# A change to a kernel

A Trainium2 kernel in raw Bass. Each change is traced through the code before it is run; then its result is given, and at the end why.

## The inputs

From the reference program:

~~~python
D_MODEL = 1024
BATCH = 1
SEQ = 256
DEPTH = 2
N_MIXERS = 2
N_RWKV_LAYERS = (DEPTH + 1) // 2
N_GMLP_LAYERS = DEPTH // 2
N_MEM = 256
RWKV_HEAD = 64
RWKV_HEADS = D_MODEL // RWKV_HEAD
LORA_DECAY = 64
LORA_AAA = 64
LORA_GATE = 160
GN_EPS = 64e-5
GMLP_CHUNK = 128
GMLP_WIDTH = 2 * D_MODEL
GMLP_GROUP_DIM = 128
GMLP_GROUPS = GMLP_WIDTH // GMLP_GROUP_DIM
XATTN_HEADS = 4
XATTN_HEAD_DIM = D_MODEL // XATTN_HEADS
D_FF = 2816
RMS_EPS = 1e-6
N_A_LAYERS = DEPTH // 2
N_B_LAYERS = DEPTH - N_A_LAYERS
A_HEADS = 8
A_KEY_DIM = 128
A_VAL_DIM = D_MODEL // A_HEADS
A_FORGET_DIM = A_HEADS * A_KEY_DIM
A_VAL_WIDTH = A_HEADS * A_VAL_DIM
A_IN_WIDTH = 2 * A_FORGET_DIM + 2 * A_VAL_WIDTH
A_CHUNK = 64
B_WINDOWS = (128, 512, 2048)
B_DILATIONS = (1, 4, 16)
B_GROUPS = 3
B_HEADS = 16
B_HEAD_DIM = D_MODEL // B_HEADS
B_QKV_WIDTH = B_GROUPS * B_HEADS * B_HEAD_DIM
B_BLOCK = 128
NUM_BUCKETS = 32
MAX_DISTANCE = 2048
EPS = 1e-6
_drawn_inputs = setup_inputs
def setup_inputs(seed=0):
    out = dict(first_inputs(seed))
    for name, value in second_inputs(seed + 1).items():
        if name != "x":
            out[name + "_2"] = value
    return out
def setup_inputs(seed=0):
    import zlib
    import numpy as np
    out = dict(_drawn_inputs(seed))
    spreads = {}
    factors = {'mem_norm': 4.624,
     'xattn_norm': 7.285,
     'rwkv_w1': 3.633,
     'rwkv_w2': 3.595,
     'rwkv_k_k': 2.846,
     'rwkv_ln_b': 6.795,
     'gmlp_v_norm': 5.664,
     'k_gain_2': 4.108,
     'b_q_gain_2': 3.857}
    for name, (base, spread) in spreads.items():
        noise = np.random.default_rng([zlib.crc32(name.encode()), seed]).standard_normal(out[name].shape)
        drawn = base * np.exp(spread * noise) if base else spread * noise
        out[name] = __import__('jax').numpy.asarray(drawn.astype(out[name].dtype))
    for name, factor in factors.items():
        out[name] = (out[name] * factor).astype(out[name].dtype)
    return out
~~~

## The kernel

This version passes the check below. Parts that the changes do not touch are left out, as marked.

~~~python
from contextlib import ExitStack
import math
import numpy as np
import concourse.bass as bass
from concourse import mybir
F32 = mybir.dt.float32
F32R = mybir.dt.float32r
I32 = mybir.dt.int32
ALU = mybir.AluOpType
ACT = mybir.ActivationFunctionType
AX = mybir.AxisListType
P = 128
T = 256
D = 1024
NC = D // P
F = 2816
FC = F // P
RING = 4
WIDE = FC // 2
# ... lines 20 to 28 left out
    def wait(self, eng, label):
        eng.wait_ge(self.sem, self.counts.get(label, 1))
class Stage:
    def __init__(self, name, tiles, per_tile, width):
        self.name, self.tiles, self.per_tile, self.width = name, tiles, per_tile, width
        self.slabs = tiles * per_tile
        self.iters = self.slabs // RING
        assert self.slabs % RING == 0
def pack_columns(names_and_widths):
    at, out = 0, {}
    for name, width in names_and_widths:
# ... lines 40 to 50 left out
COL, N_COLS = pack_columns(VECTORS)
# ... lines 52 to 54 left out
GROUPS = 3
# ... lines 56 to 93 left out
def plan(blocks):
    st = []
# ... lines 96 to 121 left out
    base, row = 0, {8: 0, WIDE: 0}
    for s in out:
        s.base, s.row = base, row[s.width]
# ... lines 125 to 131 left out
GAIN_OF = {"ffn0": "ffn1_norm0", "rwkv": "mix_norm0", "xattn0": "xattn_norm0", "ffn1": "ffn2_norm0",
# ... lines 133 to 135 left out
UNSPLIT = ("final_norm", "mix_norm0")
def run(eng, stage, body, between=None):
# ... lines 138 to 153 left out
class Resources:
    def __init__(self, nc, ctx, io, counts):
# ... lines 156 to 161 left out
        self.hi = sb("hi", [P, RING, WIDE * P], F32R)
        self.lo = sb("lo", [P, RING, WIDE * P], F32R)
# ... lines 164 to 172 left out
        self.base = -(-nc.sbuf_base // 64) * 64
# ... lines 174 to 190 left out
        self.bank = [ctx.enter_context(nc.psum_tensor(f"bank{b}", [P, 512], F32)) for b in range(8)]
# ... lines 192 to 194 left out
        self.lo_ready = sem("lo_ready")
        self.slab_used = sem("slab_used")
        self.banks_freed = sem("banks_freed")
# ... lines 198 to 215 left out
        self.act_done = Steps(sem("mixer_activations"), counts.setdefault("mixer_activations", {}))
        self.dve_done = Steps(sem("mixer_vectors"), counts.setdefault("mixer_vectors", {}))
        self.pool_done = Steps(sem("mixer_pool"), counts.setdefault("mixer_pool", {}))
        self.loads_before = 0
    def at(self, name, offset, shape, dt=F32):
# ... lines 221 to 226 left out
    def v1(self, name, c):
# ... lines 228 to 230 left out
class Shared:
# ... lines 232 to 238 left out
    def act_hi(self, act, s, q, width, turn):
        k, w = self.k, width * P
        if not width:
            return
        act.wait_ge(k.landed[q], 16 * (turn + 1))
        if not (isinstance(s, int) and s < RING):
            act.wait_ge(k.slab_used, s - (RING - 1))
        act.activation(k.hi[:, q, :w], k.raw[:, q, :w], ACT.Copy).then_inc(k.hi_ready, 1)
    def dve_lo(self, dve, s, q, width):
        k = self.k
        if not width:
            return
        w = width * P
        dve.wait_ge(k.hi_ready, s + 1)
        dve.tensor_tensor(k.lo[:, q, :w], k.raw[:, q, :w], k.hi[:, q, :w].bitcast(F32),
                          ALU.subtract).then_inc(k.lo_ready, 1)
    def sp_stage(self, sp, st):
        k = self.k
        src, w = (k.io["w8"], 8 * P) if st.width == 8 else (k.io["w11"], WIDE * P)
        def body(i, _):
            for q in range(RING):
                s = st.base + RING * i + q
                if not (isinstance(s, int) and s < RING):
                    sp.wait_ge(k.lo_ready, s - (RING - 1))
                sp.dma_start(k.raw[:, q, :w], src[bass.ds(st.row + RING * i + q, 1), :, :].rearrange(
                    "a p w -> p (a w)")).then_inc(k.landed[q], 16)
        first = 1 if st.base == 0 else 0
# ... lines 266 to 275 left out
    def pe_slab(self, pe, s, bank, moving, ready=None, chunks=range(NC), first=True, whole=True, spare=3):
        k, q = self.k, s % RING
        pe.wait_ge(k.lo_ready, s + 1)
        pe.wait_ge(k.banks_freed, RING + s + 1 - spare)
        out = bank[:, :T]
        for kc in chunks:
            if ready:
                ready(kc)
            xh, xl = moving(kc)
            wh, wl = (w[:, q, kc * P:(kc + 1) * P] for w in (k.hi, k.lo))
            last = kc == NC - 1
            pe.matmul(out, wh, xh, start=first and kc == 0, stop=False)
            pe.matmul(out, wh, xl, start=False, stop=False)
            mm = pe.matmul(out, wl, xh, start=False, stop=last)
        if whole:
            mm.then_inc(k.slab_used, 1)
    def keys_hi(self, act, c):
        k = self.k
        act.activation(k.Kh[:, c, :], k.X[:, c, :], ACT.Copy, scale=k.v1("kv_norm", c)).then_inc(k.kv_hi, 1)
    def keys_lo(self, dve, c):
        k = self.k
        dve.wait_ge(k.kv_hi, c + 1)
        dve.scalar_tensor_tensor(k.Kl[:, c, :], k.X[:, c, :], k.v1("kv_norm", c), k.Kh[:, c, :].bitcast(F32),
                                 ALU.mult, ALU.subtract).then_inc(k.kv_lo, 1)
    def act_stage(self, act, st, follow=None, between=None):
        k = self.k
        def body(i, ahead):
            for q in range(RING):
                if follow:
# ... lines 305 to 311 stand in the diff
                if chunks.start and middle:
                    middle()
                for q in range(2):
                    s, last = st.base + q, chunks.stop == st.width
                    if not last:
                        pe.wait_ge(k.lo_ready, s + 1)
                        pe.wait_ge(k.banks_freed, s + 1)
                    for kc in chunks:
                        ready(0, kc)
                        xh, xl = moving(0, kc)
                        wh, wl = (w[:, q, kc * P:(kc + 1) * P] for w in (k.hi, k.lo))
                        pe.matmul(k.bank[q][:, :T], wh, xh, start=kc == 0, stop=False)
                        pe.matmul(k.bank[q][:, :T], wh, xl, start=False, stop=False)
                        mm = pe.matmul(k.bank[q][:, :T], wl, xh, start=False, stop=last)
                    if last:
                        mm.then_inc(k.slab_used, 1)
        def body(i, skip=0):
            for q in range(skip, RING):
                s, kg = st.base + RING * i + q, q % st.per_tile
                pe.wait_ge(k.lo_ready, s + 1)
                if kg == 0:
                    pe.wait_ge(k.banks_freed, s + 1)
                out = k.bank[q - kg][:, :T]
                for kc in range(st.width):
                    if q < st.per_tile:
                        ready(kg, kc)
                    xh, xl = moving(kg, kc)
                    wh, wl = (w[:, q, kc * P:(kc + 1) * P] for w in (k.hi, k.lo))
                    first, last = kg == kc == 0, kg == st.per_tile - 1 and kc == st.width - 1
                    pe.matmul(out, wh, xh, start=first, stop=False)
# ... lines 342 to 352 stand in the diff
        elif after_first:
            first_pair(None if late else after_first)
            body(0, 2)
            if late:
                after_first()
            with pe.Fori(1, st.iters) as i:
                body(i)
        else:
            with pe.Fori(0, st.iters) as i:
                body(i)
    def pe_first_stage(self, pe, st, late=False):
        self.split_n["pe"] += NC
        self.pe_stage_h(pe, st, lambda: self.norm(pe, "pe"), late)
    def pe_stage_h(self, pe, st, after_first=None, late=False, rest=False):
        k, n = self.k, self.split_n["pe"] - NC
        self.pe_stage(pe, st, lambda kg, kc: (k.Hh[:, kc, :], k.Hl[:, kc, :]),
                      lambda kg, kc: pe.wait_ge(k.h_lo, n + kc + 1), after_first=after_first, late=late, rest=rest)
    def dve_project(self, dve, st, dest, scaled=True, before=None, between=None):
        k = self.k
        if scaled:
            dve.wait_ge(k.rstd_ready, self.norm_n["dve"])
        def body(i, ahead):
            for q in range(RING):
                s = st.base + RING * i + q
                dve.wait_ge(k.slab_used, s + 1)
                if before:
                    before(i, q)
                if scaled:
                    ins = dve.tensor_tensor(dest(i, q), k.bank[q][:, :T], k.R[:], ALU.mult)
                else:
                    ins = dve.tensor_copy(dest(i, q), k.bank[q][:, :T])
                ins.then_inc(k.banks_freed, 1)
                self.dve_lo(dve, s + RING, q, ahead)
        run(dve, st, body, between)
    def prep(self, eng, e, src, gain, c, split=True, square=True, wait=None):
        k = self.k
        ns, nq = self.split_n[e] + c, self.square_n[e] + c
        if e == "act":
            if wait:
                wait(c)
            if split:
                eng.activation(k.Hh[:, c, :], src[:, c, :], ACT.Copy, scale=k.v1(gain, c)).then_inc(k.h_hi, 1)
# ... lines 395 to 413 left out
    def prep_all(self, eng, e, src, gain, split=True, square=True, wait=None):
        for c in range(NC):
            self.prep(eng, e, src, gain, c, split, square, wait)
        self.prepped(e, split, square)
    def prepped(self, e, split=True, square=True):
        self.split_n[e] += NC * split
        self.square_n[e] += NC * square
    def act_resid(self, act, st, gain, keys=False):
        k, split = self.k, gain not in UNSPLIT
        for c in range(NC):
# ... lines 424 to 426 left out
            if gain:
                self.prep(act, "act", k.X, gain, c, split,
                          wait=lambda _: act.wait_ge(k.banks_freed, RING + s + st.per_tile))
# ... lines 430 to 437 left out
    def dve_resid(self, dve, st, coef, gain, keys=False):
        k, split = self.k, gain not in UNSPLIT
        late = st.per_tile == 1
        def prepare(c):
            dve.wait_ge(k.banks_freed, RING + st.base + (c + 1) * st.per_tile)
            self.prep(dve, "dve", k.X, gain, c, split)
        for c in range(NC):
            s = st.base + c * st.per_tile
            dve.wait_ge(k.slab_used, s + st.per_tile)
            dve.scalar_tensor_tensor(k.X[:, c, :], k.bank[s % RING][:, :T], coef, k.X[:, c, :],
                                     ALU.mult, ALU.add).then_inc(k.banks_freed, st.per_tile)
# ... lines 449 to 486 left out
class FeedForward:
    def __init__(self, sh, name, order, nxt, keys_next=False, keys_now=False):
        self.sh, self.k, self.n, self.next_gain = sh, sh.k, order, nxt
        self.keys_next, self.keys_now = keys_next, keys_now
        self.st_in, self.st_out = sh.stage[f"ffn_in{name[3]}"], sh.stage[f"ffn_out{name[3]}"]
    def pe(self, pe):
        sh, k = self.sh, self.k
        sh.pe_first_stage(pe, self.st_in, late=self.n == 0)
        done = 2 + FC * self.n
        sh.pe_stage(pe, self.st_out,
                    lambda kg, kc: (k.Ah[:, kg * WIDE + kc, :], k.Al[:, kg * WIDE + kc, :]),
                    lambda kg, kc: pe.wait_ge(k.al_ready, done + WIDE * kg + kc + 1))
    def act(self, act):
        sh, k, st = self.sh, self.k, self.st_in
# ... lines 501 to 503 left out
        def body(i, ahead):
            for j in range(2):
                m, s = 2 * i + j, st.base + RING * i + 2 * j
                g = FC * self.n + m
                turn = st.base // RING + i + 1
                act.wait_ge(k.gate_scaled, g + 1)
                act.wait_ge(k.a_ready, g + 1)
                act.activation(k.sgate[:, j, :], k.gate[:, j, :], ACT.Silu).then_inc(k.silu_done, 1)
                sh.act_hi(act, s + RING, 2 * j, ahead, turn)
                sh.act_hi(act, s + 1 + RING, 2 * j + 1, ahead, turn)
                act.wait_ge(k.a_ready, g + 3)
                act.activation(k.Ah[:, bass.ds(m, 1), :].rearrange("p a t -> p (a t)"), k.act32[:, j, :],
                               ACT.Copy).then_inc(k.ah_ready, 1)
        run(act, st, body)
        sh.act_resid(act, self.st_out, self.next_gain, self.keys_next)
    def dve(self, dve):
        sh, k, st = self.sh, self.k, self.st_in
# ... lines 521 to 525 left out
        def body(i, ahead):
            for j in range(2):
                m, s = 2 * i + j, st.base + RING * i + 2 * j
                g = FC * self.n + m
                dve.wait_ge(k.slab_used, s + 1)
                dve.wait_ge(k.silu_done, g + 1)
                dve.tensor_tensor(k.gate[:, j, :], k.bank[2 * j][:, :T], k.R[:], ALU.mult).then_inc(k.gate_scaled, 1)
                sh.dve_lo(dve, s + RING, 2 * j, ahead)
                dve.wait_ge(k.slab_used, s + 2)
                dve.wait_ge(k.a_ready, g + 1)
                dve.tensor_tensor(k.up[:, j, :], k.bank[2 * j + 1][:, :T], k.R[:], ALU.mult).then_inc(k.banks_freed, 2)
                dve.wait_ge(k.silu_done, g + 3)
                dve.wait_ge(k.banks_freed, RING + s + 2)
                dve.wait_ge(k.al_ready, g + 1)
                dve.tensor_tensor(k.act32[:, j, :], k.sgate[:, j, :], k.up[:, j, :], ALU.mult).then_inc(k.a_ready, 1)
                sh.dve_lo(dve, s + 1 + RING, 2 * j + 1, ahead)
                dve.wait_ge(k.ah_ready, g + 1)
                dve.wait_ge(k.a_ready, g + 3)
                dve.tensor_tensor(k.Al[:, bass.ds(m, 1), :].rearrange("p a t -> p (a t)"), k.act32[:, j, :],
                                  k.Ah[:, bass.ds(m, 1), :].rearrange("p a t -> p (a t)").bitcast(F32),
                                  ALU.subtract).then_inc(k.al_ready, 1)
        run(dve, st, body)
        sh.dve_resid(dve, self.st_out, 0.5, self.next_gain, self.keys_next)
class Memory:
    def __init__(self, sh):
        self.sh, self.k, self.st = sh, sh.k, sh.stage["mem_kv"]
# ... lines 552 to 554 left out
    def pe_half(self, pe, i):
        sh, k, n = self.sh, self.k, self.sh.split_n["pe"]
        s, half = i // 2, i % 2
        sh.pe_slab(pe, self.st.base + s, k.bank[s], lambda kc: (k.Hh[:, kc, :], k.Hl[:, kc, :]),
                   (lambda kc: pe.wait_ge(k.h_lo, n + kc + 1)) if s == 0 else None, chunks=range(4 * half, 4 * half + 4),
                   first=half == 0, whole=half == 1, spare=RING)
    def pe_rest(self, pe):
        sh = self.sh
        sh.split_n["pe"] += NC
        sh.pe_stage_h(pe, self.st, rest=True)
    def pe_values(self, pe):
        k = self.k
        for b in range(4):
            pe.wait_ge(k.banks_freed, RING + self.st.base + NC + 2 * b + 2)
            for j in range(4):
                c, half = 2 * b + j // 2, j % 2
                ins = pe.transpose(k.bank[4 + b][:, j * P:(j + 1) * P], self.VT[:, c, half * P:(half + 1) * P], k.ident)
            k.pe_done.done(ins, f"mem.vt{b}")
# ... lines 573 to 580 left out
        st = self.st
        self.sh.act_hi(act, st.base + s + RING, s % RING, st.width if s + RING < st.slabs else st.ahead, (st.base + s) // RING + 1)
    def dve_slab(self, dve, s):
        sh, k, st = self.sh, self.k, self.st
        at, q = st.base + s, s % RING
# ... lines 586 to 588 left out
        dve.wait_ge(k.slab_used, at + 1)
        dve.tensor_tensor(out, k.bank[q][:, :T], k.R[:], ALU.mult).then_inc(k.banks_freed, 1)
# ... lines 591 to 598 left out
class CrossAttention:
    HEADS, DH = 4, 256
    def __init__(self, sh, name, nxt):
        self.sh, self.k, self.name, self.next_gain = sh, sh.k, name, nxt
# ... lines 603 to 610 left out
        self.st = k.at(n + "st", a + 32 * KB, [P, 4, 4, 2])
    def pe(self, pe):
        sh, k, n = self.sh, self.k, self.name
        sh.pe_first_stage(pe, self.sq)
        def scores(h):
            pe.wait_ge(k.banks_freed, RING + self.sq.base + 2 * h + 2)
            if h == 0:
                pe.wait_ge(k.rstd_ready, sh.norm_n["pe"])
                k.act_done.wait(pe, "mem.v3")
# ... lines 620 to 656 left out
        sh, k, n = self.sh, self.k, self.name
# ... lines 658 to 681 left out
        sh, k, n = self.sh, self.k, self.name
# ... lines 683 to 709 left out
class GatedMlp:
    G = 16
    def __init__(self, sh, name, nxt):
        self.sh, self.k, self.next_gain = sh, sh.k, nxt
# ... lines 714 to 716 left out
        self.U, self.V = self.UV[:, :self.G, :], self.UV[:, self.G:, :]
# ... lines 718 to 731 left out
        sh, k, G = self.sh, self.k, self.G
# ... lines 733 to 763 left out
        sh, k, st = self.sh, self.k, self.uv
# ... lines 765 to 788 left out
    def dve(self, dve):
        sh, k, st = self.sh, self.k, self.uv
# ... lines 791 to 802 left out
        for b in range(8):
            k.pe_done.wait(dve, f"g.sv{b}")
            ps = k.bank[4 + b % 4][:].rearrange("p (g c t) -> p g c t", g=2, c=2)
            bs = self.BS[:, 2 * b:2 * b + 2, :].unsqueeze(2).broadcast_to([P, 2, 2, P])
# ... lines 807 to 820 left out
        self.sh, self.k, self.next_gain = sh, sh.k, nxt
# ... lines 822 to 836 left out
class Hgrn2:
    H = 8
    def __init__(self, sh, name, nxt):
        self.sh, self.k, self.next_gain = sh, sh.k, nxt
# ... lines 841 to 843 left out
        self.Q, self.CUM, self.K, self.V, self.G = (big(n, a + 8 * KB * j) for j, n in enumerate(("Q", "CUM", "K", "V", "G")))
# ... lines 845 to 853 left out
    def pe(self, pe):
        sh, k, H = self.sh, self.k, self.H
# ... lines 856 to 893 left out
        for b in range(4):
# ... lines 895 to 902 left out
            for j in range(2):
                h = 2 * b + j
                v0, v1 = self.VT[:, 0, h * P:(h + 1) * P], self.VT[:, 1, h * P:(h + 1) * P]
# ... lines 906 to 924 left out
    def act(self, act):
        sh, k, H = self.sh, self.k, self.H
# ... lines 927 to 931 left out
        def project(x, dst=None):
            st = sh.stage[f"hgrn_{x}"]
            def silu(i, q):
                act.wait_ge(k.banks_freed, RING + st.base + RING * i + q + 1)
                a = dst[:, bass.ds(RING * i + q, 1), :].rearrange("p a t -> p (a t)")
                act.activation(a, a, ACT.Silu).then_inc(k.proj_act, 1)
            sh.act_stage(act, st, silu if dst else None)
# ... lines 939 to 978 left out
    def dve(self, dve):
        sh, k, H, C = self.sh, self.k, self.H, self.C
# ... lines 981 to 994 left out
        def project(x, dst):
            sh.dve_project(dve, sh.stage[f"hgrn_{x}"],
                           lambda i, q: dst[:, bass.ds(RING * i + q, 1), :].rearrange("p a t -> p (a t)"))
# ... lines 998 to 1086 left out
class Dilated:
    ORDER = tuple((x, g) for x in "kqv" for g in range(GROUPS))
    def __init__(self, sh, name, nxt):
        self.sh, self.k, self.next_gain = sh, sh.k, nxt
        k, a = sh.k, sh.k.A0
        nc = k.nc
        self.base = sh.stage["dil_k0"].base
        self.so = sh.stage["dil_o"]
        self.K = [k.at(f"dK{z}", a + 3 * z * KB, [P, GROUPS, T]) for z in range(2)]
# ... lines 1096 to 1103 left out
        self.st = k.at("dst", a + 37 * KB, [P, 4, 2, 2])
# ... lines 1105 to 1124 left out
        sh, k = self.sh, self.k
# ... lines 1126 to 1130 left out
    def pe(self, pe):
        sh, k = self.sh, self.k
# ... lines 1133 to 1165 left out
        moving = lambda kc: (self.Oh[:, kc, :], self.Ol[:, kc, :])
        ready = lambda kc: k.dve_done.wait(pe, f"d.ol{kc}")
# ... lines 1168 to 1170 left out
        sh.pe_slab(pe, s, k.bank[0], moving, ready, chunks=range(last - 1), whole=False)
# ... lines 1172 to 1199 left out
    def pe_values(self, pe, c):
        k = self.k
        k.dve_done.wait(pe, f"d.v{c}")
        k.act_done.wait(pe, f"d.rq{c}")
        if c:
            k.dve_done.wait(pe, f"d.o{2 * c - 1}")
        if c >= 2:
            k.dve_done.wait(pe, f"d.ol{c - 2}")
        for half in range(2):
            for g in range(GROUPS):
                j = GROUPS * half + g
                out = k.bank[7][:, j * P:(j + 1) * P] if j < 4 else k.bank[3][:, (j - 4) * P:(j - 3) * P]
                ins = pe.transpose(out, self.VF[:, g, half * P:(half + 1) * P], k.ident)
        k.pe_done.done(ins, f"d.vt{c}")
# ... lines 1214 to 1250 left out
        for half in range(2):
# ... lines 1252 to 1257 left out
    def pe_heads(self, pe, c):
# ... lines 1259 to 1261 left out
        if c == NC - 1:
            k.dve_done.wait(pe, f"d.ol{c - 1}")
        for half in range(2):
# ... lines 1265 to 1267 left out
        sh, k = self.sh, self.k
# ... lines 1269 to 1340 left out
        k.act_done.done(act.activation(r, r, ACT.Exp, scale=-0.5), f"d.rq{c}")
    def act_values(self, act, c):
        k = self.k
        k.pe_done.wait(act, f"d.vt{c}")
        flat = self.VT[:].rearrange("p h g f -> p (h g f)")
# ... lines 1346 to 1350 left out
        for half in range(2):
# ... lines 1352 to 1368 left out
    def dve(self, dve):
        sh, k = self.sh, self.k
        d = lambda ins, label: k.dve_done.done(ins, label)
        kg, qg = (k.vec[:, COL[n]:COL[n] + GROUPS] for n in ("k_gain", "q_gain"))
        d(dve.scalar_tensor_tensor(self.GG[:], kg, HEAD ** -0.5, qg, ALU.mult, ALU.mult), "d.gg")
        for c in range(NC):
            z = c % 2
            for i, (x, g) in enumerate(self.ORDER):
# ... lines 1377 to 1379 left out
                dve.wait_ge(k.slab_used, s + 1)
# ... lines 1381 to 1387 left out
                ins.then_inc(k.banks_freed, 1)
                if g == GROUPS - 1:
                    dve.wait_ge(k.banks_freed, RING + s + 1)
# ... lines 1391 to 1433 left out
        for half in range(2):
# ... lines 1435 to 1444 left out
        for half in range(2):
# ... lines 1446 to 1453 left out
class Rwkv7:
# ... lines 1455 to 1457 left out
        self.sh, self.k, self.next_gain = sh, sh.k, nxt
        k = sh.k
        self.st = {x: sh.stage[f"rwkv_{x}"] for x in "rkvo"}
# ... lines 1461 to 1463 left out
        self.split = {"r": (big("Sah", 16, F32R), big("Sal", 24, F32R)), "v": (big("Sbh", 32, F32R), big("Sbl", 40, F32R))}
# ... lines 1465 to 1467 left out
        self.R, self.K, self.V, self.SIG, self.A, self.G = (big(n, kb) for n, kb in
            (("R", 72), ("K", 80), ("V", 48), ("SIG", 88), ("A", 96), ("G", 56)))
# ... lines 1470 to 1506 left out
    def pe(self, pe):
        sh, k, st = self.sh, self.k, self.st
        sh.norm(pe, "pe")
# ... lines 1510 to 1516 stand in the diff
        k.dve_done.wait(pe, "r.xw1")
# ... lines 1518 to 1524 left out
        for x, bank, cols in (("g", 7, slice(0, 128)), ("h", 4, slice(128, 160))):
# ... lines 1526 to 1543 left out
        for pair in range(4):
            n = 8 + pair
            k.act_done.wait(pe, f"r.l2{n - 4}")
            for j in range(2):
                out, f = k.bank[4 + pair][:, j * T:(j + 1) * T], slice((2 * pair + j) * P, (2 * pair + j + 1) * P)
# ... lines 1549 to 1561 stand in the diff
        sh.memory.pe_values(pe)
        sh.pe_stage(pe, st["o"], lambda kg, kc: (self.Oh[:, kc, :], self.Ol[:, kc, :]),
                    lambda kg, kc: k.dve_done.wait(pe, f"r.ol{kc}"))
    def pe_round(self, pe, n):
        steps = {}
        if 0 <= n < NC:
            steps.update(self.pe_invert(pe, n))
        if 0 <= n - 1 < NC:
            steps.update(self.pe_after(pe, n - 1))
# ... lines 1571 to 1585 stand in the diff
            if i == 0:
                k.dve_done.wait(pe, f"r.ct5{c}")
            if i == 4:
                k.act_done.wait(pe, f"r.x1{c}")
# ... lines 1590 to 1592 left out
            if i == 5:
                k.dve_done.wait(pe, f"r.gt{c}")
# ... lines 1595 to 1602 left out
    def pe_key_norm(self, pe, p):
        k = self.k
        k.act_done.wait(pe, f"r.sq{p}")
        if p >= 2:
            k.dve_done.wait(pe, f"r.g2a{p - 2}")
        elif p:
            k.dve_done.wait(pe, "r.max0")
        else:
            k.act_done.wait(pe, "r.l211")
        k.pe_done.done(pe.matmul(k.bank[7][:, :T], k.head_ones, self.SQ[:], start=True, stop=True), f"r.rb{p}")
    def pe_finish(self, pe, o):
        k = self.k
        def mean():
            k.act_done.wait(pe, f"r.y{o}")
            k.dve_done.wait(pe, f"r.ys{o}")
            if o + 2 < NC:
                k.dve_done.wait(pe, f"r.g1b{o + 2}")
# ... lines 1620 to 1622 left out
        def bs():
            k.dve_done.wait(pe, f"r.bp{o}")
            if o + 2 < NC:
                k.act_done.wait(pe, f"r.t1{o + 2}")
            k.pe_done.done(pe.matmul(k.bank[5][:, :T], k.head_ones, self.BP[:], start=True, stop=True), f"r.bs{o}")
        def var():
            k.act_done.wait(pe, f"r.ysq{o}")
            k.dve_done.wait(pe, f"r.ht{o}")
            k.pe_done.done(pe.matmul(k.bank[6][:, :T], k.head_ones, self.YSQ[:], start=True, stop=True), f"r.var{o}")
        return {"mean": mean, "bs": bs, "var": var}
    def pe_before(self, pe, c):
        k, z, AR = self.k, c % 2, self.ar(c)
        def l():
            if c >= 2:
                k.act_done.wait(pe, f"r.x1{c - 2}")
                k.act_done.wait(pe, f"r.y{c - 2}")
            else:
# ... lines 1640 to 1645 stand in the diff
                    ins = pe.matmul(k.bank[(2, 7)[e]][self.rows(i), hf * CHUNK:(hf + 1) * CHUNK], AR[f, hf, 0, i * CHUNK:(i + 1) * CHUNK],
                                    self.bk(c, 0)[f, at:at + CHUNK], start=True, stop=True, skip_group_check=True)
            k.pe_done.done(ins, f"r.l{c}")
        def gram(kind, banks, label):
            for hf in range(2):
                for e in range(2):
                    f = self.rows(e)
                    ins = pe.matmul(k.bank[banks[e]][:, hf * T:(hf + 1) * T], self.bk(c, kind)[f, hf * P:(hf + 1) * P],
                                    AR[f, hf, :, :].rearrange("p k t -> p (k t)"), start=True, stop=True)
# ... lines 1655 to 1661 stand in the diff
                k.dve_done.wait(pe, f"r.gt{c - 2}")
            elif c:
                k.dve_done.wait(pe, "r.g1b0")
            gram(0, (3, 4), f"r.g1{c}")
        def t1():
            if c >= 2:
# ... lines 1668 to 1673 stand in the diff
            k.pe_done.done(ins, f"r.t1{c}")
        def t2():
            if c >= 2:
# ... lines 1677 to 1682 stand in the diff
                    ins = pe.transpose(k.bank[6][:, o:o + P], self.bk(c, kind)[:, hf * P:(hf + 1) * P], k.ident)
            k.pe_done.done(ins, f"r.t2{c}")
        def g2():
            k.dve_done.wait(pe, f"r.l{c}")
            gram(1, (7, 2), f"r.g2{c}")
        return {"l": l, "g1": g1, "t1": t1, "t2": t2, "g2": g2}
# ... lines 1689 to 1695 left out
    def pe_invert(self, pe, c):
        k, z = self.k, c % 2
        D, DT, LN = self.D[z], self.DT[z], self.LN[z]
        steps = {}
        for lv in range(1, self.LEVELS + 1):
            a, b = self.level_banks(c, lv)
            def tiles(out, left, right):
                for u in range(4):
                    for i in range(2):
                        ins = pe.matmul(out[self.rows(i), u * 32:(u + 1) * 32], left(u, i), right(u, i),
                                        start=True, stop=True, skip_group_check=True)
# ... lines 1707 to 1712 stand in the diff
                else:
                    k.dve_done.wait(pe, f"r.cd{lv - 1}{c}")
# ... lines 1715 to 1730 left out
    def pe_after(self, pe, c):
        k, z, AR = self.k, c % 2, self.ar(c)
        AX, VT, BKT, LN, MQ = self.AX[z], self.VT[z], self.BKT[z], self.LN[z], self.MQ[z]
        nxt = c + 1 < NC
        half_of = {0: (0, 0), 1: (0, 2), 2: (1, 1)}
        def x1():
            k.dve_done.wait(pe, f"r.g2b{c + 1 if nxt else c}")
            if not nxt:
                k.act_done.wait(pe, f"r.x1{c - 1}")
            k.act_done.wait(pe, f"r.t1{c}")
# ... lines 1741 to 1747 left out
        def w():
            if nxt:
                k.dve_done.wait(pe, f"r.g1a{c + 1}")
            else:
                k.act_done.wait(pe, f"r.w{c - 1}")
            k.act_done.wait(pe, f"r.x1{c}")
# ... lines 1754 to 1760 left out
        def gt():
            k.act_done.wait(pe, f"r.w{c}")
            k.act_done.wait(pe, f"r.t2{c}")
            k.dve_done.wait(pe, f"r.yc{c - 1}" if c else "r.g1b1")
# ... lines 1765 to 1770 left out
        def u_():
            if c:
                k.dve_done.wait(pe, f"r.bv{c - 1}")
# ... lines 1774 to 1783 left out
        def zj(j):
            k.dve_done.wait(pe, f"r.u{c}" if j == 1 else f"r.z1{c}")
# ... lines 1786 to 1789 left out
        def ys():
            k.dve_done.wait(pe, f"r.z2{c}")
# ... lines 1792 to 1797 left out
        def ht():
# ... lines 1799 to 1807 left out
        def y():
            if c + 3 < NC:
                k.dve_done.wait(pe, f"r.max{c + 3}")
            elif nxt:
                k.dve_done.wait(pe, f"r.g2a{c + 1}")
# ... lines 1813 to 1822 left out
    def act(self, act):
        sh, k, st = self.sh, self.k, self.st
# ... lines 1825 to 1835 left out
        def split(x, src):
# ... lines 1837 to 1851 left out
        for n in range(12):
# ... lines 1853 to 1859 left out
            else:
                dst, b = (self.SIG, "w0") if kind == "w" else (self.A, "a0")
                for j in range(2):
                    c = 2 * pair + j
                    d(act.activation(dst[:, c, :], k.bank[4 + n % 4][:, j * T:(j + 1) * T], ACT.Sigmoid, bias=k.v1(b, c)), f"r.l2{n}")
        split("v", self.XV)
        act.preload_act_table_set("natural_log_exp_and_others")
        def first_keys():
# ... lines 1868 to 1877 stand in the diff
        for s in range(2, sh.memory.st.slabs):
            sh.memory.act_slab(act, s)
        sh.memory.act_values(act)
        sh.act_resid(act, st["o"], self.next_gain)
    def act_keys(self, act, p):
# ... lines 1883 to 1886 left out
        d(act.activation(self.SQ[:], self.K[:, p, :], ACT.Square, scale=k.v1("k_k", p)), f"r.sq{p}")
        d(act.activation(self.KN[:], self.K[:, p, :], ACT.Copy, scale=k.v1("k_k", p)), f"r.kn{p}")
        d(act.activation(self.TA[:], self.A[:, p, :], ACT.Identity, bias=self.OMA[:, p:p + 1], scale=k.v1("k_a", p)), f"r.ta{p}")
        d(act.activation(self.NA[:], self.A[:, p, :], ACT.Copy, scale=-1.0), f"r.na{p}")
    def act_round(self, act, n):
        k = self.k
        d = lambda ins, label: k.act_done.done(ins, label)
# ... lines 1894 to 1899 stand in the diff
        if n == NC - 1:
            k.pool_done.wait(act, f"r.B{NC - 1}")
        splits(0, 1)
        if after:
            k.pe_done.wait(act, f"r.x1{a}")
            d(act.activation(self.AX[a % 2][:, 1], k.bank[2][:, :T].rearrange("p (u f) -> p u f", u=4), ACT.Copy), f"r.x1{a}")
        if post:
            k.dve_done.wait(act, f"r.yc{o}")
# ... lines 1908 to 1915 left out
        if pre:
# ... lines 1917 to 1921 left out
            k.dve_done.wait(act, f"r.max{p}")
            d(act.activation(self.SS[:], self.SS[:], ACT.Ln), f"r.lnk{p}")
# ... lines 1924 to 1929 stand in the diff
            k.act_done.wait(act, f"r.lny{o}")
            d(act.activation(self.RS[:], self.RS[:], ACT.Exp, scale=-0.5), f"r.rs{o}")
# ... lines 1932 to 1941 left out
        if before:
            z = b % 2
# ... lines 1944 to 1951 stand in the diff
        if before:
            k.pe_done.wait(act, f"r.t2{b}")
# ... lines 1954 to 1959 stand in the diff
            k.dve_done.done(ins, label)
        def dw(ins, label):
# ... lines 1962 to 1965 left out
        def mixed(x, j, dst):
            for c in range(NC):
                d(dve.scalar_tensor_tensor(dst[:, c, :], self.DX[:, c, :], k.v1(f"mu{j}", c), self.H[:, c, :], ALU.mult, ALU.add),
# ... lines 1969 to 1982 left out
        def low(x, src):
            for half in range(2):
                sl = slice(4 * half, 4 * half + 4)
                k.act_done.wait(dve, f"r.{x}hi{half}")
                d(dve.tensor_tensor(self.split[x][1][:, sl, :], src[:, sl, :], self.split[x][0][:, sl, :].bitcast(F32), ALU.subtract), f"r.{x}lo")
        flat = lambda t: (lambda i, q: t[:, bass.ds(RING * i + q, 1), :].rearrange("p a t -> p (a t)"))
# ... lines 1989 to 1995 left out
        sh.dve_project(dve, st["r"], flat(self.R), scaled=False)
# ... lines 1997 to 1999 left out
        k.act_done.wait(dve, "r.vhi0")
        low("v", self.XV)
# ... lines 2002 to 2010 stand in the diff
        sh.dve_resid(dve, st["o"], 1.0, self.next_gain)
    def dve_round(self, dve, n):
        steps = {}
        if 0 <= n < NC:
            steps.update(self.dve_invert(dve, n))
        if 0 <= n - 1 < NC:
            steps.update(self.dve_after(dve, n - 1))
        if 0 <= n + 1 < NC:
            steps.update(self.dve_before(dve, n + 1))
        if n + 2 < NC:
            steps.update(self.dve_keys(dve, n + 2))
        if 0 <= n - 2 < NC:
            steps.update(self.dve_finish(dve, n - 2))
        if 0 <= n - 3 < NC:
            steps["ol"] = lambda: self.dve_low(dve, n - 3)
        mem = self.sh.memory
        if n == NC - 1:
            k = self.k
            k.pool_done.wait(dve, f"r.B{n}")
# ... lines 2030 to 2037 stand in the diff
            self.sh.prepped("dve")
        if n == NC:
            self.sh.norm_exp(dve, "dve")
# ... lines 2041 to 2046 stand in the diff
            if p:
# ... lines 2048 to 2052 left out
        def largest():
            k.pe_done.wait(dve, f"r.rb{p}")
            k.dve_done.done(dve.tensor_scalar(self.SS[:], k.bank[7][:, :T], 1e-24, None, ALU.max), f"r.max{p}")
        def kn():
# ... lines 2057 to 2059 left out
    def dve_finish(self, dve, o):
        k = self.k
        def yc():
            k.pe_done.wait(dve, f"r.mean{o}")
            if o:
                k.dve_done.wait(dve, f"r.ol{o - 1}")
# ... lines 2066 to 2068 left out
        def bv():
            k.pe_done.wait(dve, f"r.bs{o}")
            k.dve_done.done(dve.tensor_tensor(self.BV[:], k.bank[5][:, :T], self.V[:, o, :], ALU.mult), f"r.bv{o}")
        def yn():
            k.act_done.wait(dve, f"r.rs{o}")
            k.dve_done.done(dve.scalar_tensor_tensor(self.YC[:], self.YC[:], k.v1("ln_w", o), self.RS[:], ALU.mult, ALU.mult), f"r.yn{o}")
        def total():
            k.dve_done.wait(dve, f"r.yn{o}")
# ... lines 2077 to 2082 left out
    def dve_before(self, dve, c):
# ... lines 2084 to 2090 left out
        def gram(kind, e, bank):
            def step():
# ... lines 2093 to 2101 left out
    def dve_invert(self, dve, c):
        k, z = self.k, c % 2
        steps = {}
# ... lines 2105 to 2124 left out
    def dve_after(self, dve, c):
        k = self.k
        def gt():
            k.pe_done.wait(dve, f"r.gt{c}")
# ... lines 2129 to 2140 left out
        def ht():
            k.pe_done.wait(dve, f"r.ht{c}")
            r = self.ar(c)[:, :, 1, :]
            k.dve_done.done(dve.tensor_tensor(r, r, k.bank[6][:, :T].rearrange("p (h t) -> p h t", h=2), ALU.add), f"r.ht{c}")
        def ys():
            k.pe_done.wait(dve, f"r.ys{c}")
# ... lines 2147 to 2150 left out
        def bp():
            if c:
                k.pe_done.wait(dve, f"r.bs{c - 1}")
# ... lines 2154 to 2156 left out
    def pool(self, pool):
        sh, k, st = self.sh, self.k, self.st
        d = lambda ins, label: k.pool_done.done(ins, label)
        k.dve_done.wait(pool, "r.vlo")
# ... lines 2161 to 2174 left out
    def pool_round(self, pool, n):
# ... lines 2176 to 2180 left out
        def chunks(t):
            return t.rearrange("p (h i t) -> p h i t", h=2, i=2)
        if p < NC:
# ... lines 2184 to 2187 left out
            if p >= 2:
                k.pe_done.wait(pool, f"r.t2{p - 2}")
            if p >= 5:
                k.dve_done.wait(pool, f"r.yc{p - 5}")
# ... lines 2192 to 2198 left out
        if 0 <= b < NC:
            z = b % 2
            ident4 = bcast(self.DIAG[:, 2, :], 4)
            k.dve_done.wait(pool, f"r.g1b{b}")
# ... lines 2203 to 2227 left out
def program(nc, io, blocks, counts):
    with ExitStack() as ctx:
        k = Resources(nc, ctx, io, counts)
        sh = Shared(k, blocks)
        first = GAIN_OF[[b for b in blocks if b != "mem"][0]]
        st0 = sh.stages[0]
        memory = Memory(sh) if "mem" in blocks else None
        sh.memory = memory
        body = make_blocks(sh, blocks)
# ... lines 2237 to 2239 left out
        def _(sp):
# ... lines 2241 to 2252 left out
            sp.wait_ge(k.banks_freed, RING + sh.n_slabs)
# ... lines 2254 to 2282 left out
        def _(dve):
            dve.sem_inc(k.banks_freed, RING)
# ... lines 2285 to 2360 left out
    for st in plan(blocks)[0]:
# ... lines 2362 to 2370 left out
def extra_layout(out, a):
# ... lines 2372 to 2375 left out
    for x in "wag":
        w1 = a[f"rwkv_{x}1"][0]
# ... lines 2378 to 2397 left out
~~~

## The check

Each version is built for the chip and then run in the instruction-level simulator with its race detector on. The run must end, and the outputs must be finite and agree with the reference within bounds. A version can fail by a data race, a semaphore race, a deadlock, NaN or inf, wrong values, a read of memory that it has not written, or a refusal by the build. The simulator fills memory that was never written with NaN and refuses most reads of bytes that still belong to an earlier tile.

## Change 1, to the kernel above

~~~diff
--- before.py
+++ after.py
@@ -305,7 +305,7 @@
                     follow(i, q)
                 self.act_hi(act, st.base + RING * i + q + RING, q, ahead, st.base // RING + i + 1)
         run(act, st, body, between)
-    def pe_stage(self, pe, st, moving, ready, between=None, after_first=None, late=False, rest=False):
+    def pe_stage(self, pe, st, moving, ready, between=None, after_first=None, late=False, rest=False, chunks_first=False):
         k = self.k
         def first_pair(middle):
             for chunks in (range(st.width - 1), range(st.width - 1, st.width)):
@@ -342,11 +342,29 @@
                     pe.matmul(out, wh, xl, start=False, stop=False)
                     mm = pe.matmul(out, wl, xh, start=False, stop=last)
                 mm.then_inc(k.slab_used, 1)
+        def by_chunks():
+            for kc in range(st.width):
+                ready(0, kc)
+                for q in range(RING):
+                    if kc == 0:
+                        pe.wait_ge(k.lo_ready, st.base + q + 1)
+                        pe.wait_ge(k.banks_freed, st.base + q + 1)
+                    xh, xl = moving(0, kc)
+                    wh, wl = (w[:, q, kc * P:(kc + 1) * P] for w in (k.hi, k.lo))
+                    pe.matmul(k.bank[q][:, :T], wh, xh, start=kc == 0, stop=False)
+                    pe.matmul(k.bank[q][:, :T], wh, xl, start=False, stop=False)
+                    mm = pe.matmul(k.bank[q][:, :T], wl, xh, start=False, stop=kc == st.width - 1)
+                    if kc == st.width - 1:
+                        mm.then_inc(k.slab_used, 1)
         if between:
             assert st.iters == 2
             body(0)
             between()
             body(1)
+        elif chunks_first:
+            by_chunks()
+            with pe.Fori(1, st.iters) as i:
+                body(i)
         elif rest:
             with pe.Fori(1, st.iters) as i:
                 body(i)
@@ -1510,7 +1528,8 @@
         def project(x, between=None):
             hi, lo = self.split[x]
             sh.pe_stage(pe, st[x], lambda kg, kc: (hi[:, kc, :], lo[:, kc, :]),
-                        lambda kg, kc: k.dve_done.wait(pe, f"r.rlo{kc}" if x == "r" else f"r.{x}lo"), between)
+                        lambda kg, kc: k.dve_done.wait(pe, f"r.rlo{kc}" if x == "r" else f"r.{x}lo"), between,
+                        chunks_first=x == "r")
         project("r")
         pe.wait_ge(k.mixer_loads, self.loads)
         pe.wait_ge(k.rstd_ready, sh.norm_n["pe"])
@@ -1549,13 +1568,8 @@
                 pe.matmul(out, self.G2[:, 0, f], self.LG[:, 0, :], start=True, stop=False)
                 ins = pe.matmul(out, self.G2[:32, 1, f], self.LG[:32, 1, :], start=False, stop=True)
             k.pe_done.done(ins, f"r.l2{n}")
-        def first_gram():
-            self.pe_round(pe, -1)
-            k.dve_done.wait(pe, "r.g2b0")
-        project("k", lambda: self.pe_round(pe, -2))
-        project("v", first_gram)
-        pe.wait_ge(k.banks_freed, RING + st["v"].base + NC)
-        for n in range(NC + 2):
+        project("k")
+        for n in range(-2, NC + 2):
             self.pe_round(pe, n)
         sh.memory.pe_rest(pe)
         k.dve_done.wait(pe, f"r.yn{NC - 1}")
@@ -1571,15 +1585,38 @@
         if 0 <= n + 1 < NC:
             steps.update(self.pe_before(pe, n + 1))
         if n + 2 < NC:
-            steps["rb"] = lambda: self.pe_key_norm(pe, n + 2)
+            steps["rb0" if n == -2 else "rb"] = lambda: self.pe_key_norm(pe, n + 2)
         if 0 <= n - 2 < NC:
             steps.update(self.pe_finish(pe, n - 2))
         if n >= NC:
             steps.update(self.pe_memory(pe, n))
-        for step in ("e1", "x1", "mean", "bs", "c1", "m0", "w", "m1", "e2", "gt", "u", "rb", "m2", "c2", "z1", "m3", "var", "e3", "ht",
-                     "y", "c3", "m4", "z2", "g1", "m5", "e4", "ys", "l", "c4", "t1", "e5", "g2", "c5", "t2"):
+        steps.update(self.pe_values(pe, n))
+        for step in ("rb0", "v0", "v1", "e1", "v4", "x1", "mean", "bs", "c1", "v5a", "m0", "w", "m1", "e2", "gt", "u", "v5b", "rb", "v6a", "m2", "c2", "v6b", "z1", "m3",
+                     "var", "e3", "v7", "ht", "y", "c3", "m4", "z2", "g1", "v2", "m5", "e4", "ys", "l", "c4", "v3a", "t1", "e5", "g2",
+                     "v3b", "c5", "t2"):
             if step in steps:
                 steps[step]()
+    def pe_values(self, pe, n):
+        k, sh, base = self.k, self.sh, self.st["v"].base
+        hi, lo = self.split["v"]
+        banks = (0, 1, 0, 1, 2, 4, 6, 5)
+        free = {4: (k.dve_done, "r.g2b0"), 5: (k.dve_done, "r.g1b0"), 6: (k.act_done, "r.t20"), 7: (k.act_done, "r.t10")}
+        def part(s, half=None):
+            if half != 1 and s in free:
+                free[s][0].wait(pe, free[s][1])
+            if s == 0:
+                k.dve_done.wait(pe, "r.vlo")
+            chunks = range(NC) if half is None else range(4 * half, 4 * half + 4)
+            sh.pe_slab(pe, base + s, k.bank[banks[s]], lambda kc: (hi[:, kc, :], lo[:, kc, :]), chunks=chunks,
+                       first=half != 1, whole=half != 0, spare=2 if s in (2, 3) else RING)
+        if n == -2:
+            return {"v0": lambda: part(0), "v1": lambda: part(1)}
+        if n == -1:
+            return {"v2": lambda: part(2), "v3a": lambda: part(3, 0), "v3b": lambda: part(3, 1)}
+        if n == 0:
+            return {"v4": lambda: part(4), "v5a": lambda: part(5, 0), "v5b": lambda: part(5, 1), "v6a": lambda: part(6, 0),
+                    "v6b": lambda: part(6, 1), "v7": lambda: part(7)}
+        return {}
     def pe_memory(self, pe, n):
         k, sh, c = self.k, self.sh, NC - 1
         def half(i):
@@ -1640,6 +1677,8 @@
                 k.dve_done.wait(pe, f"r.max{c + 1}")
                 if c == 1:
                     k.dve_done.wait(pe, "r.g2b0")
+            if c == 1:
+                pe.wait_ge(k.banks_freed, RING + self.st["v"].base + 5)
             for hf in range(2):
                 for i, e in ((0, 0), (1, 1), (1, 0), (0, 1)):
                     f, at = self.rows(e), hf * P + i * CHUNK
@@ -1655,7 +1694,9 @@
             k.pe_done.done(ins, label)
         def g1():
             if c == 0:
-                pe.wait_ge(k.banks_freed, RING + self.st["v"].base + RING)
+                pe.wait_ge(k.banks_freed, RING + self.st["v"].base)
+            elif c == 1:
+                pe.wait_ge(k.banks_freed, RING + self.st["v"].base + 6)
             k.pool_done.wait(pe, f"r.B{c}")
             if c >= 2:
                 k.act_done.wait(pe, f"r.w{c - 2}")
@@ -1668,6 +1709,9 @@
                 k.dve_done.wait(pe, f"r.ys{c - 2}")
             elif c:
                 k.act_done.wait(pe, "r.t10")
+                pe.wait_ge(k.banks_freed, RING + self.st["v"].base + 8)
+            else:
+                pe.wait_ge(k.banks_freed, RING + self.st["v"].base + 1)
             for hf in range(2):
                 pe.transpose(k.bank[5][:, hf * P:(hf + 1) * P], AR[:, hf, 0, :], k.ident)
                 ins = pe.transpose(k.bank[5][:, (2 + hf) * P:(3 + hf) * P], self.V[:, c, hf * P:(hf + 1) * P], k.ident)
@@ -1677,6 +1721,7 @@
                 k.dve_done.wait(pe, f"r.ht{c - 2}")
             elif c:
                 k.act_done.wait(pe, "r.t20")
+                pe.wait_ge(k.banks_freed, RING + self.st["v"].base + 7)
             for kind in range(2):
                 for hf in range(2):
                     o = (2 * kind + hf) * P
@@ -1707,6 +1752,8 @@
                 return ins
             def e(lv=lv, a=a):
                 if lv == 1:
+                    if c == 0:
+                        pe.wait_ge(k.banks_freed, RING + self.st["v"].base + 4)
                     k.pool_done.wait(pe, f"r.d{c}")
                     if c:
                         k.dve_done.wait(pe, f"r.ct4{c - 1}")
@@ -1868,10 +1915,8 @@
             act.wait_ge(k.banks_freed, RING + st["k"].base + RING)
             k.dve_done.wait(act, "r.oma")
             self.act_keys(act, 0)
-            self.act_round(act, -2)
         sh.act_stage(act, st["k"], between=first_keys)
-        sh.act_stage(act, st["v"], between=lambda: self.act_round(act, -1))
-        for n in range(NC + 2):
+        for n in range(-2, NC + 2):
             self.act_round(act, n)
             if n == NC - 3:
                 act.dma_start(sh.memory.M[:], k.io["mem"]).then_inc(k.mem_loaded, 16)
@@ -1894,6 +1939,10 @@
         a, b, p, o = n - 1, n + 1, n + 2, n - 2
         after, before, pre, post = 0 <= a < NC, 0 <= b < NC, p < NC, 0 <= o < NC
         mem = self.sh.memory
+        def high(at, s):
+            if n == at:
+                base = self.st["v"].base
+                self.sh.act_hi(act, base + s + RING, s % RING, 8, (base + s) // RING + 1)
         def splits(*cs):
             for c in cs if n == NC - 1 else ():
                 mem.act_split(act, c)
@@ -1924,6 +1973,9 @@
             k.act_done.wait(act, f"r.lnk{p}")
             d(act.activation(self.SS[:], self.SS[:], ACT.Exp, scale=-0.5), f"r.rn{p}")
             d(act.activation(self.PT[:, p, :], self.PPX[:, :, CHUNK], ACT.Copy), f"r.pt{p}")
+        for s in (4, 5, 6, 7):
+            high(0, s)
+        high(-2, 0)
         if post:
             k.pe_done.wait(act, f"r.var{o}")
             d(act.activation(self.RS[:], k.bank[6][:, :T], ACT.Ln, bias=k.col(C_GN_EPS), scale=1.0 / HEAD), f"r.lny{o}")
@@ -1944,8 +1996,10 @@
             k.pe_done.wait(act, f"r.t1{b}")
             d(act.activation(self.AX[z][:, 0], k.bank[5][:, :T].rearrange("p (u f) -> p u f", u=4), ACT.Copy), f"r.t1{b}")
             d(act.activation(self.VT[z][:], k.bank[5][:, T:].rearrange("p (h f) -> p h f", h=2), ACT.Copy), f"r.t1{b}")
+        high(-1, 2)
         if n >= -1 and p + 1 < NC or n == -2:
             self.act_keys(act, p + 1)
+        high(-2, 1)
         if post:
             k.pool_done.wait(act, f"r.yg{o}")
             d(act.activation(self.Oh[:, o, :], self.YC[:], ACT.Copy), f"r.oh{o}")
@@ -1954,6 +2008,7 @@
             src = k.bank[6][:].rearrange("p (k h f) -> p h k f", k=2, h=2)
             d(act.activation(self.BKT[z][:, 0:2, :, :], src, ACT.Copy, scale=k.col(LOW)), f"r.t2{b}")
             d(act.activation(self.BKT[z][:, 2, :, :], src[:, 0, :, :], ACT.Copy, scale=k.col(HIGH)), f"r.t2{b}")
+        high(-1, 3)
     def dve(self, dve):
         sh, k, st = self.sh, self.k, self.st
         def d(ins, label):
@@ -2002,9 +2057,8 @@
         k_a = k.vec[:, COL["k_a"]:COL["k_a"] + NC]
         d(dve.tensor_scalar(self.OMA[:], k_a, -1.0, 1.0, ALU.mult, ALU.add), "r.oma")
         k.act_done.wait(dve, "r.l27")
-        sh.dve_project(dve, st["k"], flat(self.K), scaled=False, between=lambda: self.dve_round(dve, -2))
-        sh.dve_project(dve, st["v"], flat(self.V), scaled=False, between=lambda: self.dve_round(dve, -1))
-        for n in range(NC + 3):
+        sh.dve_project(dve, st["k"], flat(self.K), scaled=False)
+        for n in range(-2, NC + 3):
             self.dve_round(dve, n)
         for s in range(4, sh.memory.st.slabs):
             sh.memory.dve_slab(dve, s)
@@ -2030,8 +2084,10 @@
             steps.update({f"m{c}": (lambda c=c: mem.dve_split(dve, c)) for c in range(NC)})
         if n == NC + 1:
             steps.update({"m1": lambda: mem.dve_slab(dve, 0), "m4": lambda: mem.dve_slab(dve, 1)})
-        for step in ("e1", "m0", "ol", "yc", "bv", "m1", "c1", "m2", "scan", "e2", "gt", "u", "max", "m3", "c2", "z1", "kn", "e3", "ht",
-                     "c3", "z2", "m4", "m5", "g1a", "g1b", "e4", "ys", "l", "c4", "yn", "m6", "e5", "sum", "g2a", "m7", "c5", "g2b", "bp"):
+        if -2 <= n <= 0:
+            steps.update({f"v{s}": (lambda s=s: self.dve_value(dve, s)) for s in ((0, 1), (2, 3), (4, 5, 6, 7))[n + 2]})
+        for step in ("e1", "v4", "m0", "ol", "yc", "bv", "m1", "c1", "m2", "scan", "e2", "gt", "u", "v5", "max", "v0", "m3", "c2", "v6",
+                     "z1", "kn", "v1", "e3", "v7", "ht", "c3", "z2", "m4", "m5", "g1a", "g1b", "v2", "e4", "ys", "l", "v3", "c4", "yn", "m6", "e5", "sum", "g2a", "m7", "c5", "g2b", "bp"):
             if step in steps:
                 steps[step]()
         if n == NC - 1:
@@ -2041,6 +2097,11 @@
         if n == NC + 1:
             mem.dve_slab(dve, 2)
             mem.dve_slab(dve, 3)
+    def dve_value(self, dve, s):
+        k, at = self.k, self.st["v"].base + s
+        dve.wait_ge(k.slab_used, at + 1)
+        dve.tensor_copy(self.V[:, s, :], k.bank[(0, 1, 0, 1, 2, 4, 6, 5)[s]][:, :T]).then_inc(k.banks_freed, 1)
+        self.sh.dve_lo(dve, at + RING, s % RING, 8)
     def dve_keys(self, dve, p):
         k = self.k
         def scan():
~~~

### Trace

1. Hunks, in order.
- `pe_stage` gains `chunks_first`; `by_chunks` fills banks 0–3 with the chunk loop outside the slab loop. It touches `lo_ready`, `banks_freed` and `slab_used`.
- Rwkv7 `pe`: `r` uses `chunks_first`; `k` runs whole; the `v` stage is dropped, and rounds run from -2.
- `pe_round`: steps `v0`..`v7` and `rb0` are added. `pe_values` computes the value slabs into banks (0,1,0,1,2,4,6,5).
- `pe_before` and `pe_invert`: new or altered `banks_freed` waits in `l`, `g1`, `t1`, `t2`, `e1`.
- `act`: the `v` stage is removed, and rounds run from -2. `act_round` gains `high(at, s)`, which calls `act_hi` (`hi`, `hi_ready`, `landed`, `slab_used`).
- `dve`: the `v` stage is removed. `dve_value` copies a bank to `V`, frees the bank and calls `dve_lo`. Step names `v0`..`v7` enter the DVE list.

2. `by_chunks`. Does each bank start with a clean group? Banks 0–3 are separate, `start=kc == 0` falls on each bank's first matmul, and bank q waits `banks_freed >= st.base + q + 1`, which is RING plus the slabs through base+q-4. That covers the previous owner of bank q. The three matmuls per chunk keep their order, and `slab_used` rises once per slab in order 0..3. `Fori(1, st.iters)` does the rest. This closes on `pe.wait_ge(k.banks_freed, st.base + q + 1)`.

3. PSUM ownership of the value slabs; call the `v` base B.
- v0 and v1 use spare 4: they wait for B+1 and B+2, so k slabs B-4 and B-3 are out of banks 0 and 1.
- v2 and v3 use spare 2: RING+B+1 and RING+B+2, so v0 and v1 are out of banks 0 and 1.
- v4 (bank 2) waits `r.g2b0`, v5 (bank 4) `r.g1b0`, v6 (bank 6) `r.t20`, v7 (bank 5) `r.t10`.
- Later users: `l` of c=1 waits RING+B+5 (bank 2 is free), `g1` of c=1 +6 (bank 4), `t2` +7 (bank 6), `t1` +8 (bank 5).
- `e1` of c=0 waits +4, so v0–v3 have left banks 0 and 1. The bodies of `level_banks` are left out.
- `g1` of c=0 waits RING+B, so the k stage is out of banks 2 and 3, and `l` follows it on the PE queue.
- `t1` of c=0 reads `V[:, 0]` after RING+B+1. For c=1 the +8 wait covers all of `V`.

No unowned bank appears in these lines.

4. Round -2 across engines. Does `dve_value(0)` come free? DVE order is scan, max, v0, kn, v1. PE order is rb0, v0, v1. ACT passes `r.max0`, does lnk, rn and pt, then `high(-2, 0)`, then keys(1), then `high(-2, 1)`.
- DVE v0 needs `slab_used >= B+1`, which PE gives, then `hi_ready >= B+5` for slab B+4.
- ACT gives that after `r.max0`, and max precedes v0 on DVE.
- kn follows v0, and v1 needs `hi_ready >= B+6` after keys(1).

The printed lines show no cycle. The waits that open `act_keys` are left out, but no DVE step of this round comes after v1.

5. Round -1. DVE order is scan, max, kn, g1a, g1b, v2, l, v3, g2a, g2b. ACT passes `r.max1`, then waits `r.t10`, and only then runs `high(-1, 2)`. Can PE reach t1(0) while DVE stands in v2? PE order is rb, g1, v2, l, v3a, t1, g2, v3b, t2.
- `l` needs `r.max1`, which is earlier on DVE.
- v3a needs `lo_ready >= B+4`, delivered by the k stage's look-ahead, and RING+B+2, delivered by v1.
- t1(0) needs RING+B+1.

So t1 issues, ACT runs `high(-1, 2)`, DVE finishes v2 (hi_ready B+7) and then `l`. PE g2 waits `r.l0` and v3b follows. DVE v3 receives `slab_used >= B+4`. ACT waits t2(0), which PE issues after v3b, and then `high(-1, 3)` gives hi_ready B+8. This round closes.

6. Round 0, the DVE side. Steps present are e1, v4, c1, scan, e2, v5, max, c2, v6 and so on. The list reads `"e1", "v4", "m0", ... "scan", "e2", "gt", "u", "v5", "max"`. So v4 is issued before both scan and max of p = 2.
`dve_value(4)` runs at = B+4: it waits `slab_used >= B+5`, copies bank 2, increments `banks_freed`, then calls `self.sh.dve_lo(dve, at + RING, s % RING, 8)`. Width 8 is not zero, so `dve.wait_ge(k.hi_ready, s + 1)` with s = B+8 demands hi_ready >= B+9.

7. Who raises `hi_ready` to B+9? Each `act_hi` adds one per slab; through round -1 the count is B+8, since highs 0–3 made slabs B+4..B+7. The ninth is `high(0, 4)`, with argument base + 4 + RING = B+8. It sits in `for s in (4, 5, 6, 7): high(0, s)`, after the `if pre:` block. With n = 0, p = 2 < NC, so `pre` is true and that block issues `k.dve_done.wait(act, f"r.max{p}")`, that is `r.max2`, then lnk, rn and pt, before any `high(0, …)`.

8. Can `r.max2` be posted before DVE leaves v4? Its only printed producer is `largest` in `dve_keys`: `k.dve_done.done(dve.tensor_scalar(self.SS[:], k.bank[7][:, :T], ...), f"r.max{p}")`. `dve_keys(dve, n + 2)` enters round n = 0 with p = 2 and is issued in DVE program order after v4. The map closing that function is left out, but all three of its steps (scan, max, kn) stand after v4 in the list, so whichever name `largest` carries, it is later. VectorE's queue is strict FIFO by the Trainium skill's PSUM page, so max cannot pass a blocked subtract. ScalarE is strict FIFO too, so the Copy of `high(0, 4)` cannot pass the blocked Ln.

9. Can another increment satisfy either wait? `dve_done` is a counter in DVE order, and its value for `r.max2` counts steps past v4; DVE issues none while it is stopped. `hi_ready` is raised only by `act_hi` in the printed lines, on ACT. PE could go on to rb of p = 2 after v5b, but that feeds DVE's max and leaves the cycle standing. So DVE v4 waits for ACT's slab B+8, and ACT waits for DVE's max2: a cycle on every schedule.

10. Remaining places. The same inversion would hold v5, whose `high(0, 5)` also follows `r.max2`. v6 and v7 come after max on DVE and would be served. The ring refill in `sp` waits `lo_ready` and only stops as a consequence. The new operands are an SBUF `tensor_copy` from PSUM on VectorE and `F32R` matmul slices like those already used, so no refusal follows from them.

11. Weighing: bank ownership and the two early rounds close on their waits. The certain fault is round 0, where DVE stands in v4's `dve_lo` for `hi_ready` B+9 while ACT has not passed `r.max2`. No earlier race was found in the printed lines. The forecast is a hang in the first full round of the mixer.

Verdict before the run: it deadlocks (chance of passing: 4 in 100).

### Result

The version deadlocked.

~~~text
DeadlockException: Deadlock detected!
simulate(): machine quiescent with 49 timeline(s) still parked — deadlock:
  core 0 I-11552: parked on SemWait { wait: SyncWait { sync_type: semaphore, id: 137, ant_name: Some("mixer_vectors"), wait_mode: sem_ge_imm, wait_value: Some(101), wait_reg: None }, receive_overhead_ns: 29 }
  core 0 I-2030: parked on SemWait { wait: SyncWait { sync_type: semaphore, id: 136, ant_name: Some("mixer_activations"), wait_mode: sem_ge_imm, wait_value: Some(67), wait_reg: None }, receive_overhead_ns: 8 }
  core 0 I-22168: parked on SemWait { wait: SyncWait { sync_type: semaphore, id: 105, ant_name: Some("lo_ready"), wait_mode: sem_ge_reg, wait_value: None, wait_reg: Some("SP_tmp_451") }, receive_overhead_ns: 0 }
  core 0 I-2604: parked on SemWait { wait: SyncWait { sync_type: semaphore, id: 137, ant_name: Some("mixer_vectors"), wait_mode: sem_ge_imm, wait_value: Some(104), wait_reg: None }, receive_overhead_ns: 4 }
[cut]
~~~

## Trying a fix

Steps 7 to 10 found it. In the cut message, `mixer_vectors` 101 and 104 await VectorE steps. `mixer_activations` 67 awaits ScalarE, and `lo_ready` is the queue `sp`. Slabs 4 and 5 must be split before the `pre` block; the DVE order can stay.

~~~diff
--- before.py
+++ after.py
@@ -1953,4 +1953,6 @@
             k.pe_done.wait(act, f"r.x1{a}")
             d(act.activation(self.AX[a % 2][:, 1], k.bank[2][:, :T].rearrange("p (u f) -> p u f", u=4), ACT.Copy), f"r.x1{a}")
+        for s in (4, 5):
+            high(0, s)
         if post:
             k.dve_done.wait(act, f"r.yc{o}")
@@ -1974,5 +1976,5 @@
             d(act.activation(self.SS[:], self.SS[:], ACT.Exp, scale=-0.5), f"r.rn{p}")
             d(act.activation(self.PT[:, p, :], self.PPX[:, :, CHUNK], ACT.Copy), f"r.pt{p}")
-        for s in (4, 5, 6, 7):
+        for s in (6, 7):
             high(0, s)
         high(-2, 0)
~~~

Now `high(0, 4)` needs only PE's v4, and `high(0, 5)` only v5b, which PE reaches through e2 once DVE has left v4 and issued c1. DVE then passes v5 and posts `r.max2`. Highs 6 and 7 follow `pre`, as v6 and v7 follow max, and `hi_ready` keeps its slab order. The risk is a left-out ACT step that PE needs before v5b, or a race the hang hid; both look less likely than a pass. Chance of passing: 80 in 100.

The patched version passed the check.

The run confirms that highs 4 and 5 ahead of `pre` cure the cycle; the patched version was not run on a chip. It gives up starting `pre`'s left-out opening before v5b. "Needs only PE's v4" is false: `act_hi` also has `act.wait_ge(k.landed[q], 16 * (turn + 1))`. What highs 4 and 5 split is slabs B+8 and B+9, not value slabs 4 and 5 as "Slabs 4 and 5" reads. "Must be split before" is too strong: `v4` and `v5` listed after `max` would break the cycle too (not run). That DVE's c1 leads PE to v5b was a guess at left-out lines.

## Why change 1 failed

In strict FIFO queues, a wait on another engine's count may not stand ahead of a step of this engine that the other engine needs, directly or through a third, before it can raise that count. The rule comes from the code's waits and the Trainium skill's PSUM page, which makes the ScalarE and VectorE queues strict FIFO.

Before the change, the `v` stage ran all its slabs before round 0, so on ScalarE every `act_hi` that VectorE's value slabs wait for stood ahead of the wait for `r.max2`. A chip would hang on the same semaphores (not run).

The trace in hindsight. The deciding steps are 6 to 8, and they hold. Step 9's aside that PE could go on to `rb` of p = 2 is likely false: on PE `e2` stands before `v5b` and `rb` and waits `k.dve_done.wait(pe, f"r.cd{lv - 1}{c}")`, whose likely producer, DVE's `c1` (its body is left out), stands after `v4`. The cycle stands either way.

Step 8 placed `largest` by the list although the map of `dve_keys` is left out. Step 4 left the opening waits of `act_keys` unseen, and step 3 the bodies of `level_banks`. The first message prints neither the `hi_ready` wait nor the round. The patched version touches nothing of rounds -2 and -1 and keeps every bank assignment, so its pass bears out steps 3 to 5 in the simulator, those left-out lines included.

To carry over. When a stage's slab steps are woven into hand-ordered rounds on several engines, check for each step that waits on another engine's counter whether that engine's increment stands, directly or through a third engine, behind a label this engine posts only later. Look inside helpers such as `dve_lo` for the hidden wait.
